# A change to a kernel

A Trainium2 kernel in raw Bass. Each change is traced through the code before it is run; then its result is given, and at the end why.

## The inputs

From the reference program:

~~~python
D_MODEL = 1024
BATCH = 1
SEQ = 1024
DEPTH = 2
DEC_BATCH = 8
DEC_SEQ = 8
PAST_LEN = 4096
PAGE_SIZE = 128
HEAD_DIM = 64
GMLP_HEADS = 8
GMLP_WIDTH = GMLP_HEADS * HEAD_DIM
CHUNK = 128
ATTN_HEADS = 8
KV_HEADS = 2
GQA_GROUP = ATTN_HEADS // KV_HEADS
ATTN_WIDTH = ATTN_HEADS * HEAD_DIM
KV_WIDTH = KV_HEADS * HEAD_DIM
WINDOW = 128
ROPE_THETA = 10000.0
MIX_WIDTH = GMLP_WIDTH + ATTN_WIDTH
IN_WIDTH = 2 * GMLP_WIDTH + ATTN_WIDTH + 2 * KV_WIDTH
D_FF = 2816
CONV_WIDTH = 3
LN_EPS = 1e-5
DEEPNORM_ALPHA = (2.0 * DEPTH) ** 0.25
DEEPNORM_BETA = (8.0 * DEPTH) ** -0.25
NEG_INF = -1e30
kernel_name = "hybrid_gmlp_swa_sink_convffn_deepnorm_step"
_drawn_inputs = setup_inputs
def setup_inputs(seed: int = 0) -> dict:
    key = jax.random.key(seed)
    ks = jax.random.split(key, 24)
    def nrm(k, shape, scale):
        return jax.random.normal(k, shape, jnp.float32) * scale
    return {
        "x_prompt": nrm(ks[0], (BATCH, SEQ, D_MODEL), 1.0),
        "x_sample": nrm(ks[1], (DEC_BATCH, DEC_SEQ, D_MODEL), 1.0),
        "cache_swa_k": nrm(ks[2], (DEPTH, DEC_BATCH, WINDOW, KV_HEADS, HEAD_DIM), 1.0),
        "cache_swa_v": nrm(ks[3], (DEPTH, DEC_BATCH, WINDOW, KV_HEADS, HEAD_DIM), 1.0),
        "cache_conv": nrm(ks[4], (DEPTH, DEC_BATCH, CONV_WIDTH - 1, 2 * D_FF), 1.0),
        "w_in": nrm(ks[5], (DEPTH, D_MODEL, IN_WIDTH), D_MODEL ** -0.5),
        "gmlp_ln_g": 1.0 + nrm(ks[6], (DEPTH, GMLP_HEADS, HEAD_DIM), 0.02),
        "gmlp_ln_b": nrm(ks[7], (DEPTH, GMLP_HEADS, HEAD_DIM), 0.02),
        "w_spatial": nrm(ks[8], (DEPTH, GMLP_HEADS, CHUNK, CHUNK), 0.5 * CHUNK ** -0.5),
        "b_spatial": 1.0 + nrm(ks[9], (DEPTH, GMLP_HEADS, CHUNK), 0.02),
        "attn_sinks": nrm(ks[10], (DEPTH, ATTN_HEADS), 0.5),
        "w_out": nrm(ks[11], (DEPTH, MIX_WIDTH, D_MODEL), MIX_WIDTH ** -0.5 * DEEPNORM_BETA),
        "ln1_g": 1.0 + nrm(ks[12], (DEPTH, D_MODEL), 0.02),
        "ln1_b": nrm(ks[13], (DEPTH, D_MODEL), 0.02),
        "w_up": nrm(ks[14], (DEPTH, D_MODEL, 2 * D_FF), D_MODEL ** -0.5),
        "conv_w": nrm(ks[15], (DEPTH, CONV_WIDTH, 2 * D_FF), CONV_WIDTH ** -0.5),
        "conv_b": nrm(ks[16], (DEPTH, 2 * D_FF), 0.02),
        "w_down": nrm(ks[17], (DEPTH, D_FF, D_MODEL), D_FF ** -0.5 * DEEPNORM_BETA),
        "ln2_g": 1.0 + nrm(ks[18], (DEPTH, D_MODEL), 0.02),
        "ln2_b": nrm(ks[19], (DEPTH, D_MODEL), 0.02),
    }
def setup_inputs(seed=0):
    import zlib
    import numpy as np
    out = dict(_drawn_inputs(seed))
    spreads = {}
    factors = {'gmlp_ln_g': 2.733,
     'gmlp_ln_b': 2.867,
     'b_spatial': 8.0,
     'attn_sinks': 8.0,
     'conv_b': 6.132}
    for name, (base, spread) in spreads.items():
        noise = np.random.default_rng([zlib.crc32(name.encode()), seed]).standard_normal(out[name].shape)
        drawn = base * np.exp(spread * noise) if base else spread * noise
        out[name] = __import__('jax').numpy.asarray(drawn.astype(out[name].dtype))
    for name, factor in factors.items():
        out[name] = (out[name] * factor).astype(out[name].dtype)
    return out
~~~

## The kernel

This version passes the check below. Parts that the changes do not touch are left out, as marked.

~~~python
from contextlib import ExitStack
import numpy as np
import concourse.bass as bass
from concourse import mybir
F32 = mybir.dt.float32
F32R = mybir.dt.float32r
ACT = mybir.ActivationFunctionType
ALU = mybir.AluOpType
AX = mybir.AxisListType
P = 128
D, SEQ, DEPTH, DB, DS = 1024, 1024, 2, 8, 8
HD, HEADS, KV, WINDOW, PAST = 64, 8, 2, 128, 4096
DFF = 2816
NS = DB * DS
T = SEQ + NS
KD = D // P
HK = KD // 2
NB = SEQ // P
HT = SEQ // 2
HS = NS // 2
HW_ = HT + HS
CH = [(0, 384), (384, 768), (768, T)]
INT = 14
NZ = 10
# ... lines 25 to 27 left out
T_ZV, T_K, T_V, T_ZU, T_Q = 0, 4, 5, 6, 10
# ... lines 29 to 31 left out
SCALE = HD ** -0.5
# ... lines 33 to 42 left out
OUTU = len(G3) * KD
# ... lines 44 to 58 left out
        at = 1 if b == 0 else GM_V * (b - 1) + 5
    elif step == GM_V:
        at = GM_V * (b + 1) + (0 if last else 1)
    elif step <= 4 or last:
        at = GM_V * b + step
    else:
        at = GM_V * b + step + 1
# ... lines 66 to 100 left out
M_OPS = [(4, 8, 0, 3), (0, 4, 0, 3), (0, 8, 3, 4), (0, 8, 4, 5), (0, 8, 5, 8), (0, 8, 8, 9)]
M_AT = {0: (16, 0), 1: (16, P), 2: (16, 2 * P), 3: (0, 0), 4: (16, 3 * P), 5: (0, P), 6: (0, 2 * P), 7: (0, 3 * P), 8: (16, 0)}
X_TURN = (4, 6, 8)
def trunk(nc, x_prompt, x_sample, cache_k, cache_v, cache_conv, w_in, gmlp_g, gmlp_b, w_spatial,
# ... lines 105 to 108 left out
    with ctx:
        base = 16512
        cursor = [base]
        def at(name, shape, off, dt=F32):
            return nc.alloc_sbuf_tensor_at(name, shape, dt, offset=off)
# ... lines 114 to 125 left out
        ident = new("ident", [P, P])
        mask_off = cursor[0]
        mask = new("mask", [P, 3, 2 * P])
# ... lines 129 to 153 left out
        assert h_off + INT * T * 4 <= end, (h_off + INT * T * 4, end)
# ... lines 155 to 169 left out
        hT = at("hT", [P, INT, T], h_off)
# ... lines 171 to 174 left out
        zst = at("zst", [P, 4, P], f_off + 10240)
        cb = at("cb", [P, HEADS * HD], f_off + 12288)
        sq = at("sq", [P, HEADS * HD], f_off + 14336)
        BD = at("BD", [NS, HEADS, NS], f_off + 16384)
# ... lines 179 to 189 stand in the diff
        wsraw = at("wsraw", [P, HEADS, P], h_off + 13 * 4352)
        Sb = at("Sb", [P, HEADS, 2 * P], f_off)
        pTb = at("pTb", [P, 2, HEADS, P], f_off + 8192)
        kvs = at("kvs", [NS, 2 * P], a_off + 12800)
        ktok = at("ktok", [P, P], a_off + 8704)
# ... lines 195 to 200 left out
        vnew = at("vnew", [DS, DB, P], a_off + 4352)
        mix = hT[:, MIX:MIX + KD, :]
# ... lines 203 to 220 left out
        z_scr = nc.dram_tensor("z_scr", [T, D], F32, kind="Internal").ap()
        y_scr = nc.dram_tensor("y_scr", [T, D], F32, kind="Internal").ap()
        a_scr = nc.dram_tensor("a_scr", [FT, P, CV], F32, kind="Internal").ap()
        ps = ctx.enter_context(nc.psum_tensor("ps", [P, 8, 512], F32))
# ... lines 225 to 231 stand in the diff
                  "wu_landed0 wu_landed1 u_hi u_lop u_lov u_sum u_p snap_g up_mv up_in "
                  "u_u2 u_c11 u_u3 u_v u_c22 u_c21 u_c12 tap_g tap_u cv_g1 cv_g cv_u1 cv_u gelu prod a_out0 a_out1 "
                  "rows_pe rows_ev rows_out wd_landed0 wd_landed1 wd_landed2 wd_landed3 ar_landed0 ar_landed1 ar_landed2 ar_landed3 "
                  "d_hi d_lo a_hi a_lo d_used d_done gain_landed xp1 xp ln_y1 ln_y y_out0 y_out1 y_out2").split():
            S[n] = ctx.enter_context(nc.semaphore(n))
        def after(eng, name, count):
            if count > 0:
                eng.wait_ge(S[name], count)
# ... lines 240 to 254 left out
        def rows_of(t):
            return slice(P * t, P * t + tokens(t))
# ... lines 257 to 262 left out
        def m_part(op, low):
            k0, k1, t0, t1 = M_OPS[op]
            q = 8 * low
            row, col = M_AT[t0]
            return mrow[:, row + q + k0:row + q + k1, col:col + tokens(t0) * (t1 - t0)]
# ... lines 268 to 270 left out
        def block_of(f, b):
            s0 = (2 + 2 * f) % 4
            which, k0 = {B_11: (0, 0), B_12: (0, HK), B_S2: (0, 0), B_S1: (1, 0), B_22: (1, HK), B_S3: (1, HK), B_S4: (0, HK)}[b]
            return wblk[s0 + which][:, k0:k0 + HK, :]
# ... lines 275 to 281 left out
        def first_cols(t):
            return slice(max(HS, P * (t - HK)), P * (t - HK) + P)
# ... lines 284 to 288 left out
        def wc_count(l, c):
# ... lines 290 to 292 left out
            mine = [m for m in range(OUTU) if (m + 2) % 4 == slot]
# ... lines 294 to 298 left out
        def _(sp):
            sp.dma_start(ident[:], c_ident).then_inc(S["id_landed"], 16)
# ... lines 301 to 326 left out
            def up_cols(l, f):
                s0 = (2 + 2 * f) % 4
                if f == 0:
                    sp.wait_ge(S["w_lo"], l * WIO + INT + OUTU - 2)
                elif f == 1:
                    sp.wait_ge(S["w_lo"], l * WIO + INT + OUTU)
# ... lines 333 to 355 left out
            def x_rows(l, t):
                i, n = slot_of(0, t), CORD.index(t)
                if l == 0:
                    src = x_prompt[0, rows_of(t), :] if t < NB else x_sample.rearrange("b t d -> (b t) d")
                else:
                    sp.wait_ge(S[f"y_out{t % 3}"], 16 * (l * 3 - 3 + t // 3 + 1))
                    src = y_scr[rows_of(t), :]
# ... lines 363 to 368 left out
            def z_rows(l, t):
                i = slot_of(0, t)
                sp.wait_ge(S["ln_z"], c_n(l, t) + 1)
                sp.dma_start(z_scr[rows_of(t), :], rzc[i][0:tokens(t), :]).then_inc(S[f"z_out{i}"], 16)
            def z_back(l, t):
# ... lines 374 to 379 left out
                sp.dma_start(rzd[t % 3][0:tokens(t), :], z_scr[rows_of(t), :]).then_inc(S[f"rz_landed{t % 3}"], 16)
# ... lines 381 to 386 left out
            def y_rows(l, t):
                sp.wait_ge(S["ln_y"], l * NTOK + t + 1)
                if l < DEPTH - 1:
                    dst = y_scr[rows_of(t), :]
                else:
                    dst = y_prompt[0, rows_of(t), :] if t < NB else y_sample.rearrange("b t d -> (b t) d")
# ... lines 393 to 404 left out
            for b in range(NB + 1):
                if b >= XS:
                    sp.wait_ge(S["x_tr"], b - XS + 1)
                src = x_prompt[0, rows_of(b), :] if b < NB else x_sample.rearrange("b t d -> (b t) d")
# ... lines 409 to 411 left out
            def body(l):
# ... lines 413 to 418 left out
                for dst, src in ((mask[:], c_mask), (smask[:], c_smask), (selS[0:HEADS, :], c_sel)):
# ... lines 420 to 441 left out
                sp.dma_start(cosT[:], c_cos).then_inc(S["cs_landed"], 16)
                sp.dma_start(sinT[:], c_sin).then_inc(S["cs_landed"], 16)
# ... lines 444 to 447 left out
                sp.wait_ge(S["in_ev"], l * NZ + 5)
                for qd in range(4):
                    o = 32 * (qd ^ 1)
                    sp.dma_start(swk[32 * qd:32 * qd + 32, :], hT[o:o + 32, T_K, :]).then_inc(S["k_sw"], 16)
                pair_in(l, 5)
                sp.wait_ge(S["g_dve"], gm_at(l * (NB + 1), NB, 9))
                sp.dma_start(o_gv[l].rearrange("b t h d -> (b t) (h d)"), cb[0:NS, :]).then_inc(S["gv_out"], 16)
# ... lines 455 to 461 stand in the diff
                                     hT[o:o + 32, T_Q:T_Q + 4, rows_of(b)]).then_inc(S[f"q_sw{b % 2}"], 16)
                sp.wait_ge(S["in_ev"], l * NZ + 10)
                for b in range(2):
                    swap_q(b)
# ... lines 466 to 478 left out
                sp.wait_ge(S["gv_out"], 16 * (l + 1))
# ... lines 480 to 484 left out
                sp.dma_start(o_vp[l, 0].rearrange("s k d -> s (k d)"), vring[:, (NB - 1) % 2, :]).then_inc(S["kv_out"], 16)
# ... lines 486 to 498 left out
                for g in range(3):
                    for kk in range(KD):
                        c = KD * (g + 1) + kk
                        if c < OUTU:
                            out_row(l, c)
                        elif c < OUTU + 2:
                            up_cols(l, c - OUTU)
# ... lines 506 to 546 left out
            sp.wait_ge(S["gv_out"], 16 * DEPTH)
# ... lines 548 to 552 left out
        def _(pool):
            pool.memset(zero2[:], 0.0)
            pool.memset(epsT[:], EPS).then_inc(S["pad_ok"], 1)
            def lo_in(l, j):
                slot = j % 4
                pool.wait_ge(S["w_hi"], l * WIO + j + 1)
                pool.tensor_tensor(wl[j % 2][:], wraw[slot // 2][:, :, 128 * (slot % 2):128 * (slot % 2) + 128],
                                   wh[j % 2][:].bitcast(F32), ALU.subtract).then_inc(S["w_lo"], 1)
            def lo_out(l, c):
                pool.wait_ge(S["w_hi"], l * WIO + INT + c + 1)
                if c >= 2:
# ... lines 564 to 569 stand in the diff
            def sum_up(l, f, b):
                n = 4 * (l * FT + f)
                a11, a12, a21, a22 = (block_of(f, q) for q in (B_11, B_12, B_S1, B_22))
                if b == B_S1:
                    pool.wait_ge(S[f"wu_landed{f % 2}"], 32 * (l * (FT // 2) + f // 2 + 1))
                    pool.tensor_tensor(a21, a21, a22, ALU.add).then_inc(S["u_sum"], 1)
# ... lines 576 to 586 left out
            def residual(l, t):
# ... lines 588 to 590 left out
                pool.tensor_tensor(rz, rz, gain[0][0:tokens(t), :], ALU.mult).then_inc(S["xp1"], 1)
                pool.wait_ge(S["xp1"], l * NTOK + t + 1)
                pool.tensor_tensor(rz, rz, gain[1][0:tokens(t), :], ALU.add).then_inc(S["xp"], 1)
            def body(l):
                for j in range(2, 4):
                    lo_in(l, j)
                if l:
                    pool.wait_ge(S["d_done"], l * NTOK)
                pool.wait_ge(S["par_tr"], l + 1)
                pool.memset(BD[:], 0.0).then_inc(S["bd_zero"], 1)
                lo_in(l, 4)
                pool.wait_ge(S["wt_ev"], l + 1)
# ... lines 603 to 611 stand in the diff
                for b in (B_S1, B_S2, B_S4):
                    sum_up(l, 0, b)
                for b in (B_S2, B_S1, B_22):
                    lo_up(l, 0, b)
# ... lines 616 to 626 left out
                if l < DEPTH - 1:
                    lo_in(l + 1, 0)
                    lo_in(l + 1, 1)
            lo_in(0, 0)
            lo_in(0, 1)
# ... lines 632 to 634 left out
        def _(act):
            def hi_in(l, j):
# ... lines 637 to 641 left out
                if j >= 2:
                    act.wait_ge(S["in_done"], l * 3 * INT + (5 if j == 2 else 3 * (j - 1)))
# ... lines 644 to 647 left out
            def hi_out(l, c):
                act.wait_ge(S[f"wc_landed{(c + 2) % 4}"], wc_count(l, c))
                if c < 2:
                    act.wait_ge(S["in_done"], l * 3 * INT + 39 + 3 * c)
                else:
                    act.wait_ge(S["w_lo"], l * WIO + INT + c - 1)
# ... lines 654 to 656 left out
            def x_hi(l, t):
                act.wait_ge(S["x_tr"], l * NTOK + t + 1)
                src = x_bank(l, t).rearrange("p b (k t) -> p b k t", t=P)[:, :, :, 0:tokens(t)]
                act.activation(xh[:, :, rows_of(t)].rearrange("p (b k) t -> p b k t", b=2), src, ACT.Copy).then_inc(S["x_hi"], 1)
            def m_hi(l, op):
                k0, k1, t0, t1 = M_OPS[op]
                if op == 0:
                    act.wait_ge(S["in_done"], (l + 1) * 3 * INT)
# ... lines 665 to 674 left out
                act.activation(m_part(op, 0), mix[:, k0:k1, P * t0:P * t0 + tokens(t0) * (t1 - t0)], ACT.Copy).then_inc(S["m_hi"], 1)
# ... lines 676 to 684 left out
            def turned(l, t):
                act.wait_ge(S["z_tr"], c_n(l, t) + 1)
                for k in range(HK):
                    e = act.activation(mix[:, k, rows_of(t)], ps[:, 6, P * k:P * k + tokens(t)],
                                       ACT.Identity, scale=lnp[:, k:k + 1], bias=lnp[:, 8 + k:9 + k])
                e.then_inc(S["xf_ev"], 1)
            def operand_hi(l, t, part):
# ... lines 692 to 700 left out
                if t < HK:
                    act.activation(ba[:, 0:8, HS + P * t:HS + P * t + P], mix[:, :, rows_of(t)], ACT.Copy).then_inc(S["xo_hi"], 1)
                elif t < NB and part < 2:
                    cols, q = first_cols(t), 8 * part
                    act.wait_ge(S["t_sum"], ts_n(l, t, 1 + 2 * part))
                    act.activation(bt[:, 4 + q:12 + q, cols], btf[:, 24 + q:32 + q, cols], ACT.Copy).then_inc(S["xo_hi"], 1)
                elif t < NB:
                    act.activation(bt[:, 0:4, P * (t - HK):P * (t - HK) + P], mix[:, HK:KD, rows_of(t)], ACT.Copy).then_inc(S["xo_hi"], 1)
                elif part == 0:
                    act.activation(ba[:, 0:8, 0:HS], mix[:, :, SEQ:SEQ + HS], ACT.Copy).then_inc(S["xo_hi"], 1)
                elif part == 1:
                    act.wait_ge(S["t_sum"], ts_n(l, t, 7))
                    for cols in (slice(0, HS), slice(HT, HW_)):
                        e = act.activation(bt[:, 4:20, cols], btf[:, 24:40, cols], ACT.Copy)
# ... lines 715 to 745 left out
            def moves(l, f):
# ... lines 747 to 757 left out
                act.activation(x[:, :, C0:HS], zero2[:].unsqueeze(1).to_broadcast([P, 2, 2]), ACT.Copy).then_inc(S["up_in"], 1)
# ... lines 759 to 797 left out
            def body(l):
                def evac_in(p, c):
# ... lines 800 to 805 left out
                    act.wait_ge(S["in_done"], l * 3 * INT + (2 * c + p + 1 if p < 2 else 3 * p + c + 1))
                    e = act.activation(hT[:, t, a:b], ps[:, 3 * (p % 2) + c, 0:b - a], ACT.Gelu if t < 4 else ACT.Copy)
                    if c == 2:
                        e.then_inc(S["in_ev"], 1)
# ... lines 810 to 824 left out
                for b in range(NB + 1):
                    q = tokens(b)
                    n = l * (NB + 1) + b
                    act.wait_ge(S["g_dve"], gm_at(l * (NB + 1), b, 4))
                    act.activation(sq[0:q, :], cb[0:q, :], ACT.Square).then_inc(S["g_act"], 1)
                    act.wait_ge(S["g_dve"], gm_at(l * (NB + 1), b, 5))
                    act.activation(gst[0:q, 2, :], gst[0:q, 1, :], ACT.Sqrt, bias=epsT[0:q, 0:1], scale=1.0 / HD)\
                        .then_inc(S["g_act"], 1)
                    for u in (2 * b, 2 * b + 1):
                        evac_in(4 + u // 3, u % 3)
                def zu_evac(u):
                    z, (a, b) = u // 3, CH[u % 3]
                    act.wait_ge(S["in_done"], l * 3 * INT + 30 + u + 1)
                    act.activation(hT[:, T_ZU + z, a:b], ps[:, u % 2, 0:b - a], ACT.Copy).then_inc(S["zu_ev"], 1)
# ... lines 839 to 849 left out
                act.wait_ge(S["gv_out"], 16 * (l + 1))
# ... lines 851 to 854 left out
                for b in range(NB):
                    n = l * NB + b
                    for hf in range(2):
                        if hf and b:
                            o_evac(b - 1)
                        act.wait_ge(S["a_neg"], 2 * n + hf + 1)
# ... lines 861 to 863 left out
                        act.activation(ast[:, 4, 4 * hf:4 * hf + 4], ast[:, 2, 4 * hf:4 * hf + 4], ACT.Exp).then_inc(S["a_exp"], 1)
# ... lines 865 to 983 left out
        def _(dve):
# ... lines 985 to 989 left out
            def m_lo(l, op):
                k0, k1, t0, t1 = M_OPS[op]
# ... lines 992 to 994 left out
            def summed(l, which, t):
# ... lines 996 to 1003 left out
                dve.scalar_tensor_tensor(out=rz[0:q, :].rearrange("p (b n) -> p b n", n=512), in0=rz[0:q, :].rearrange("p (b n) -> p b n", n=512),
                                         scalar=ALPHA, in1=ps[0:q, 2 * i:2 * i + 2, :], op0=ALU.mult, op1=ALU.add).then_inc(S["ln_r"], 1)
# ... lines 1006 to 1011 left out
            def scaled(l, which, t):
# ... lines 1013 to 1015 left out
                if which == 0:
                    dve.wait_ge(S["ln_rs"], n + 1)
                    dve.scalar_tensor_tensor(out=nmr[0:q, i, :], in0=mv[0:q, i, 0:1], scalar=-1.0, in1=rst[0:q, i, :],
                                             op0=ALU.mult, op1=ALU.mult).then_inc(S["ln_nm"], 1)
# ... lines 1020 to 1034 left out
            def sum_third(l, t):
                cols = first_cols(t)
                right = slice(HT + cols.start, HT + cols.stop)
                dve.tensor_tensor(btf[:, 32:36, cols], mix[:, HK:KD, right], mix[:, 0:HK, right], ALU.subtract).then_inc(S["t_sum"], 1)
            def operand_sums(l, t):
                if t < NB:
                    cols = first_cols(t)
# ... lines 1042 to 1059 left out
            def operand_lo(l, t, part):
                dve.wait_ge(S["xo_hi"], xo_n(l, t, part))
                if t < HK:
                    cols = slice(HS + P * t, HS + P * t + P)
                    dst, src, hi = ba[:, 8:16, cols], mix[:, :, rows_of(t)], ba[:, 0:8, cols]
                elif t < NB and part < 2:
                    cols, q = first_cols(t), 8 * part
                    dst, src, hi = bt[:, 24 + q:32 + q, cols], btf[:, 24 + q:32 + q, cols], bt[:, 4 + q:12 + q, cols]
                elif t < NB:
                    cols = slice(P * (t - HK), P * (t - HK) + P)
# ... lines 1070 to 1072 left out
                elif part == 1:
                    cols = slice(HT, HW_)
                    dve.tensor_tensor(bt[:, 24:40, cols], btf[:, 24:40, cols], bt[:, 4:20, cols].bitcast(F32), ALU.subtract)
                    cols = slice(0, HS)
# ... lines 1077 to 1098 left out
            def joined(l, f, out):
# ... lines 1100 to 1104 left out
                if out == "c11":
                    dve.wait_ge(S["snap_g"], n + 1)
                    dve.tensor_tensor(g1, first(f), done(B_12), ALU.add).then_inc(S["u_c11"], 1)
                elif out == "u2":
                    dve.tensor_tensor(u1, first(f), done(B_S2), ALU.add).then_inc(S["u_u2"], 1)
                elif out == "v":
                    dve.wait_ge(S["u_u2"], n + 1)
                    dve.tensor_tensor(g2, u1, done(B_S1), ALU.add).then_inc(S["u_v"], 1)
                elif out == "u3":
                    dve.wait_ge(S["u_v"], n + 1)
                    dve.tensor_tensor(u1, u1, done(B_S3), ALU.add).then_inc(S["u_u3"], 1)
                elif out == "c22":
                    dve.wait_ge(S["u_v"], n + 1)
                    dve.tensor_tensor(u2, g2, done(B_S3), ALU.add).then_inc(S["u_c22"], 1)
                elif out == "c21":
                    dve.wait_ge(S["u_u3"], n + 1)
                    dve.tensor_tensor(u1, u1, done(B_22), ALU.add).then_inc(S["u_c21"], 1)
                else:
                    dve.wait_ge(S["u_c22"], n + 1)
                    dve.tensor_tensor(g2, g2, done(B_S4), ALU.add).then_inc(S["u_c12"], 1)
# ... lines 1125 to 1140 left out
            def product(l, f):
# ... lines 1142 to 1144 left out
                dve.tensor_tensor(hg[f % 2][:], hg[f % 2][:], hu[:], ALU.mult).then_inc(S["prod"], 1)
            def rows_evac(l, f):
                dve.wait_ge(S["rows_pe"], l * FT + f + 1)
                if f % 2 == 0:
                    after(dve, "rows_out", 96 * (l * (FT // 2) + f // 2))
# ... lines 1150 to 1168 left out
            def body(l):
# ... lines 1170 to 1178 left out
                dve.tensor_scalar(nsinkp[:], ps[:, 6, 480:481], -1.0, None, ALU.mult)
                dve.tensor_scalar(nsink[:], sinkb[:], -1.0, None, ALU.mult).then_inc(S["par_ev"], 1)
                dve.wait_ge(S["wt_tr"], l + 1)
                dve.tensor_copy(Wt[:], ps[:, 6:8, :].rearrange("p b (h t) -> p (b h) t", t=P)).then_inc(S["wt_ev"], 1)
                dve.wait_ge(S["in_ev"], l * NZ + 4)
                gd = S["g_dve"]
                def heads(x):
                    return x.rearrange("p (h d) -> p h d", d=HD)
                def gm(b, step):
                    q = tokens(b)
                    n = l * (NB + 1) + b
                    blk = hT[:, T_ZV:T_ZV + 4, b * P:b * P + q]
                    tok = cb[0:q, :]
                    pz = heads(ps[0:q, 6, :])
                    def behind(st):
                        dve.wait_ge(S["g_dve"], gm_at(l * (NB + 1), b, st))
                    def bc(x):
                        return x.unsqueeze(2).to_broadcast([q, HEADS, HD])
                    if step == 1:
                        e = dve.tensor_copy(zst[:, :, 0:q], blk)
                    elif step == 2:
                        dve.wait_ge(S["g_pe"], 2 * n + 1)
                        e = dve.tensor_reduce(out=gst[0:q, 0, :], in_=pz, op=ALU.add, axis=AX.X)
                    elif step == 3:
                        behind(2)
                        e = dve.tensor_scalar(gst[0:q, 0, :], gst[0:q, 0, :], -1.0 / HD, None, ALU.mult)
                    elif step == 4:
                        behind(3)
                        e = dve.tensor_tensor(heads(tok), pz, bc(gst[0:q, 0, :]), ALU.add)
                    elif step == 5:
                        dve.wait_ge(S["g_act"], 2 * n + 1)
                        e = dve.tensor_reduce(out=gst[0:q, 1, :], in_=heads(sq[0:q, :]), op=ALU.add, axis=AX.X)
                    elif step == 6:
                        dve.wait_ge(S["g_act"], 2 * n + 2)
                        e = dve.reciprocal(gst[0:q, 2, :], gst[0:q, 2, :])
                    elif step == 7:
                        behind(6)
                        e = dve.tensor_tensor(heads(tok), heads(tok), bc(gst[0:q, 2, :]), ALU.mult)
                    elif step == 8:
                        behind(7)
                        e = dve.tensor_tensor(tok, tok, gB[0:q, :], ALU.mult)
                    elif step == 9:
                        behind(8)
                        e = dve.tensor_tensor(tok, tok, bB[0:q, :], ALU.add)
                    else:
                        dve.wait_ge(S["g_pe"], 2 * n + 2)
                        if b < NB:
                            e = dve.tensor_tensor(blk, ps[:, 7, :].rearrange("p (j t) -> p j t", t=P), bT[:], ALU.add)
                        else:
                            for j in range(4):
                                f_ = ps[:, 7, 0:4 * NS].rearrange("p (j b t) -> p j b t", b=DB, t=DS)[:, j]
                                b_ = bT[:, j, 0:DS].unsqueeze(1).to_broadcast([P, DB, DS])
                                e = dve.tensor_tensor(blk[:, j, :].rearrange("p (b t) -> p b t", t=DS), f_, b_, ALU.add)
# ... lines 1232 to 1243 left out
                dve.wait_ge(S["k_sw"], 64 * (l + 1))
                dve.wait_ge(S["cs_landed"], 32 * (l + 1))
                kT = hT[:, T_K, :]
                dve.tensor_tensor(kT, kT, cosT[:], ALU.mult).then_inc(S["k_rot"], 1)
                dve.tensor_tensor(swk[:], swk[:], sinT[:], ALU.mult).then_inc(S["k_rot"], 1)
# ... lines 1249 to 1277 stand in the diff
                    dve.wait_ge(S["a_max"], k + 1)
                    dve.scalar_tensor_tensor(out=ast[:, 1, hs], in0=ast[:, 0, hs], scalar=-1.0, in1=nsink[:, hs],
                                             op0=ALU.mult, op1=ALU.min).then_inc(S["a_m"], 1)
                    dve.wait_ge(S["a_m"], k + 1)
                    dve.tensor_tensor(ast[:, 2, hs], ast[:, 1, hs], sinkb[:, hs], ALU.add).then_inc(S["a_neg"], 1)
                def softmax_out(b, hf):
                    k, hs = 2 * (l * NB + b) + hf, slice(4 * hf, 4 * hf + 4)
                    dve.wait_ge(S["a_exp"], k + 1)
                    dve.tensor_tensor(ast[:, 5, hs], ast[:, 3, hs], ast[:, 4, hs], ALU.add).then_inc(S["a_den"], 1)
                    dve.wait_ge(S["a_den"], k + 1)
                    dve.reciprocal(ast[:, 5, hs], ast[:, 5, hs]).then_inc(S["a_rd"], 1)
                    dve.wait_ge(S["a_rd"], k + 1)
                    dve.tensor_tensor(Sb[:, hs, :], Sb[:, hs, :], ast[:, 5, hs].unsqueeze(2).to_broadcast([P, 4, 2 * P]), ALU.mult)\
                        .then_inc(S["a_nrm"], 1)
                def gate(pair):
                    dve.wait_ge(S["zu_gelu"], 2 * l + pair + 1)
# ... lines 1294 to 1300 stand in the diff
                    softmax_in(b, 1)
# ... lines 1302 to 1309 stand in the diff
                    softmax_out(b, 1)
                m_lo(l, 0)
                dve.wait_ge(S["kv_tr"], l + 1)
                dve.tensor_copy(ktok[:], ps[:, 7, P:2 * P]).then_inc(S["kv_ev"], 1)
                m_lo(l, 1)
                sd = S["s_dve"]
                qs = qr[0][:, 0:2, :].rearrange("p a c -> p (a c)").rearrange("p (b j t) -> p j b t", j=4, t=DS)
# ... lines 1317 to 1321 left out
                dve.tensor_copy(kcT[:, :, P:P + DS], hT[:, T_K, SEQ:T].rearrange("p (b t) -> p b t", t=DS)).then_inc(sd, 1)
                dve.wait_ge(S["q_sw0"], (l * 5 + 5) * 64)
                for j in range(4):
                    q_in = hT[:, T_Q + j, SEQ:T].rearrange("p (b t) -> p b t", t=DS)
                    e = dve.tensor_tensor(qs[:, j], q_in, cosT[:, SEQ:T].rearrange("p (b t) -> p b t", t=DS), ALU.mult)
                e.then_inc(sd, 1)
                dve.tensor_tensor(swq[0][:, :, 0:NS], swq[0][:, :, 0:NS], sinT[:, SEQ:T].unsqueeze(1).to_broadcast([P, 4, NS]), ALU.mult)\
                    .then_inc(sd, 1)
                s_after(3)
                dve.tensor_tensor(qs, qs, seqs(swq[0][:, :, 0:NS]), ALU.add).then_inc(sd, 1)
# ... lines 1332 to 1345 left out
                dve.scalar_tensor_tensor(out=Ss[:], in0=src, scalar=SCALE, in1=smask[:].unsqueeze(1).to_broadcast([P, 4, P + DS]),
                                         op0=ALU.mult, op1=ALU.add).then_inc(sd, 1)
# ... lines 1348 to 1350 left out
                dve.scalar_tensor_tensor(out=sst[:, 1, :], in0=sst[:, 0, :], scalar=-1.0, in1=nsinkp[:].to_broadcast([P, 4]),
                                         op0=ALU.mult, op1=ALU.min).then_inc(sd, 1)
                s_after(12)
                dve.tensor_tensor(sst[:, 2, :], sst[:, 1, :], sinkp[:].to_broadcast([P, 4]), ALU.add).then_inc(sd, 1)
                dve.wait_ge(S["s_act"], 2 * l + 1)
                dve.tensor_tensor(sst[:, 5, :], sst[:, 3, :], sst[:, 4, :], ALU.add).then_inc(sd, 1)
# ... lines 1357 to 1359 left out
                dve.tensor_tensor(Ss[:], Ss[:], sst[:, 5, :].unsqueeze(2).to_broadcast([P, 4, P + DS]), ALU.mult).then_inc(sd, 1)
# ... lines 1361 to 1446 left out
        def _(pe):
# ... lines 1448 to 1454 left out
            def turn_x(l, t):
# ... lines 1456 to 1467 left out
                for k in range(KD):
                    e = pe.transpose(bank[:, k // 4, P * (k % 4):P * (k % 4) + q], src[0:q, P * k:P * k + P], ident[0:q, 0:q])
                e.then_inc(S["x_tr"], 1)
            def turn_z(l, t):
                n, q = c_n(l, t), tokens(t)
                pe.wait_ge(S["ln_z"], n + 1)
                after(pe, "xf_ev", n)
                after(pe, "xf_dv", n)
                for k in range(KD):
                    e = pe.transpose(ps[:, 6 + k // 4, P * (k % 4):P * (k % 4) + q], rzc[slot_of(0, t)][0:q, P * k:P * k + P], ident[0:q, 0:q])
# ... lines 1478 to 1486 left out
            def body(l):
# ... lines 1488 to 1509 left out
                def in_chunk(p, c):
                    if c == 0:
                        pe.wait_ge(S["w_lo"], l * WIO + p + 1)
                        if p >= 2:
                            pe.wait_ge(S["in_ev"], l * NZ + p - 1)
# ... lines 1515 to 1529 left out
                for f in range(UPT):
                    e = pe.transpose(ps[:, 6 + f // 22, 20 * (f % 22):20 * (f % 22) + 20], rows[0:20, P * f:P * f + P], ident[0:20, 0:20])
                pe.transpose(ps[:, 6, 440:472], lnraw[0:32, :], ident[0:32, 0:32])
# ... lines 1533 to 1537 left out
                for h in range(HEADS):
                    e = pe.transpose(ps[:, 6 + h // 4, P * (h % 4):P * (h % 4) + P], wsraw[:, h, :], ident[:])
                e.then_inc(S["wt_tr"], 1)
                for b in range(NB + 1):
# ... lines 1542 to 1544 left out
                    pe.wait_ge(S["g_dve"], gm_at(l * (NB + 1), b, 1))
                    for j in range(4):
                        e = pe.transpose(ps[0:q, 6, P * j:P * j + P], zst[:, j, 0:q], ident[:])
                    e.then_inc(S["g_pe"], 1)
# ... lines 1549 to 1554 left out
                    pe.wait_ge(S["g_dve"], gm_at(l * (NB + 1), b, 9))
# ... lines 1556 to 1560 left out
                    e.then_inc(S["g_pe"], 1)
                def zu(u):
                    if u % 3 == 0:
                        pe.wait_ge(S["w_lo"], l * WIO + 10 + u // 3 + 1)
                    if u < 2:
                        pe.wait_ge(S["in_ev"], l * NZ + 9)
                    else:
                        pe.wait_ge(S["zu_ev"], l * 12 + u - 1)
# ... lines 1569 to 1587 stand in the diff
                        k = 4 * (l * NB + b) + 2 * hf + sl
                        after(pe, "a_ptev", k - 1 if b or hf else 4 * l * NB)
                        for i in range(4):
                            e = pe.transpose(ps[:, 4 + sl, P * i:P * i + P], Sb[:, 4 * hf + i, P * sl:P * sl + P], ident[:])
                        e.then_inc(S["pe_tr"], 1)
                def values(b):
                    n = l * NB + b
                    pe.wait_ge(S["a_ptev"], 4 * n + 4)
                    pe.wait_ge(S["a_vr"], n + 1)
                    after(pe, "a_oev", n)
# ... lines 1598 to 1609 stand in the diff
                    for u in range(ZAT[b], ZAT[b + 1]):
                        zu(u)
                    if b < NB - 1:
                        values_in(b + 1)
                        scores(b + 1, 0)
                    turned(b, 0)
                    turned(b, 1)
# ... lines 1617 to 1623 stand in the diff
                    pe.wait_ge(S["a_oev"], (l + 1) * NB)
                    pe.transpose(ps[0:NS, 6, 0:P], hT[:, T_K, SEQ:T], ident[:])
                    pe.transpose(ps[0:NS, 6, P:2 * P], hT[:, T_V, SEQ:T], ident[:])
                    for b in range(4):
                        e = pe.transpose(ps[0:DS, 7, P * b:P * b + P], hT[:, T_V, SEQ + DS * b:SEQ + DS * b + DS], ident[:])
                    e.then_inc(sp_, 1)
                def samp_turn2():
                    pe.wait_ge(S["kvc_landed"], 32 * (l + 1))
                    pe.wait_ge(S["s_dve"], 18 * l + 6)
                    for b in range(4, DB):
                        pe.transpose(ps[0:DS, 6, P * (b - 4):P * (b - 4) + P], hT[:, T_V, SEQ + DS * b:SEQ + DS * b + DS], ident[:])
                    for b in range(4):
                        e = pe.transpose(ps[:, 7, P * b:P * b + P], kraw[:, b, :], ident[:])
                    e.then_inc(sp_, 1)
                def samp_keys():
                    pe.wait_ge(S["s_dve"], 18 * l + 7)
                    for b in range(4, DB):
                        e = pe.transpose(ps[:, 6, P * (b - 4):P * (b - 4) + P], kraw[:, b, :], ident[:])
                    e.then_inc(sp_, 1)
                def samp_scores():
                    pe.wait_ge(S["s_dve"], 18 * l + 9)
                    for g in range(4):
                        for u in range(4):
                            b, kv = 2 * g + u // 2, u % 2
                            o = 64 * kv
                            e = nc.tensor.matmul(ps[32 * u:32 * u + 32, 6 + g // 2, 256 * (g % 2):256 * (g % 2) + P + DS],
                                                 qr[0][o:o + 64, b // 4, 32 * (b % 4):32 * (b % 4) + 32], kcT[o:o + 64, b, :], start=True, stop=True)
                    e.then_inc(sp_, 1)
                def samp_turned():
                    pe.wait_ge(S["s_dve"], 18 * l + 16)
                    for g in range(4):
                        pe.transpose(ps[:, 6, P * g:P * g + P], Ss[:, g, 0:P], ident[:])
                        e = pe.transpose(ps[0:DS, 7, P * g:P * g + P], Ss[:, g, P:P + DS], ident[:])
# ... lines 1657 to 1668 left out
                def out_hi(c):
                    pe.wait_ge(S["w_hi"], l * WIO + INT + c + 1)
                    return rh[c % 2]
                def out_lo(c):
                    pe.wait_ge(S["w_lo"], l * WIO + INT + c + 1)
# ... lines 1674 to 1681 left out
                pe.wait_ge(S["a_sm"], 2 * NB * (l + 1))
# ... lines 1683 to 1805 left out
def constants():
# ... lines 1807 to 1811 left out
    cosT = np.concatenate([cos] * 4, axis=0).astype(np.float32)
    sinT = np.concatenate([-sin, sin] * 2, axis=0).astype(np.float32)
# ... lines 1814 to 1817 left out
    mask = np.stack([np.concatenate([cur, prev], 1), np.concatenate([prev, cur], 1), np.concatenate([cur, none], 1)],
# ... lines 1819 to 1821 left out
    ident = np.eye(P, dtype=np.float32)
# ... lines 1823 to 1847 left out
~~~

## The check

Each version is built for the chip and then run in the instruction-level simulator with its race detector on. The run must end, and the outputs must be finite and agree with the reference within bounds. A version can fail by a data race, a semaphore race, a deadlock, NaN or inf, wrong values, a read of memory that it has not written, or a refusal by the build. The simulator fills memory that was never written with NaN and refuses most reads of bytes that still belong to an earlier tile.

## Change 1, to the kernel above

~~~diff
--- before.py
+++ after.py
@@ -179,11 +179,9 @@
         a_off = f_off + 18432
         cosT = at("cosT", [P, T], a_off)
         sinT = at("sinT", [P, T], a_off + 4352)
-        kring = at("kring", [P, 2, P], a_off + 8704)
         vring = at("vring", [P, 2, P], a_off + 9728)
         qr = [at(f"qr{i}", [P, 4, P], a_off + 10752 + 2048 * i) for i in range(2)]
         swq = [at(f"swq{i}", [P, 4, P], a_off + 14848 + 2048 * i) for i in range(2)]
-        vst = at("vst", [P, P], a_off + 18944)
         swk = at("swk", [P, T], a_off + 8704)
         rows = at("rows", [32, UPT * P], f_off + 14336)
         xin = [at(f"xin{i}", [P, D], f_off + 4096 * i) for i in range(XS)]
@@ -225,7 +223,7 @@
         S = {}
         for n in ("id_landed const_landed x_landed0 x_landed1 x_landed2 x_landed3 x_tr x_hi x_lo par_landed cs_landed bd_landed bd_zero par_tr "
                   "par_ev wt_tr wt_ev wt_ok wa_landed0 wa_landed1 w_hi w_lo in_done in_ev zu_ev zu_gelu gated "
-                  "g_dve g_pe g_act gv_out k_sw k_rot q_sw0 q_sw1 a_pre a_sm a_max a_m a_neg a_vr a_exp a_den a_rd a_nrm "
+                  "g_dve g_pe g_act gv_out k_sw k_rot q_sw0 q_sw1 q_rot a_sm a_max a_m a_neg a_vr a_exp a_den a_rd a_nrm "
                   "a_ptev a_oev pe_vtr pe_s pe_tr pe_pv kv_tr kv_ev kv_out kvc_landed s_pe s_dve s_act s_out c_out pad_ok "
                   "m_hi m_lo wc_landed0 wc_landed1 wc_landed2 wc_landed3 c_hused c_used c_done rz_landed0 rz_landed1 rz_landed2 "
                   "ln_r ln_bn ln_ag ln_sd ln_rs ln_nm ln_z z_tr xf_ev xf_dv z_out0 z_out1 z_out2 t_sum xo_hi xo_lo "
@@ -455,7 +453,7 @@
                 pair_in(l, 6)
                 def swap_q(b):
                     if b >= 2:
-                        sp.wait_ge(S["a_pre"], (l * NB + b - 2) * 5 + 5)
+                        sp.wait_ge(S["q_rot"], 3 * (l * NB + b - 2) + 3)
                     for qd in range(4):
                         o = 32 * (qd ^ 1)
                         sp.dma_start(swq[b % 2][32 * qd:32 * qd + 32, :, 0:tokens(b)],
@@ -564,6 +562,20 @@
                     name, count = used_c(l, c - 2)
                     pool.wait_ge(S[name], count)
                 pool.tensor_tensor(rl[c % 2][:], wrow[(c + 2) % 4][:], rh[c % 2][:].bitcast(F32), ALU.subtract).then_inc(S["w_lo"], 1)
+            def rotate(l, b):
+                n, p = l * NB + b, b % 2
+                cols = slice(b * P, b * P + P)
+                if b == 0:
+                    pool.wait_ge(S["in_ev"], l * NZ + 10)
+                    pool.wait_ge(S["cs_landed"], 32 * (l + 1))
+                if b >= 2:
+                    pool.wait_ge(S["pe_s"], 2 * (n - 2) + 2)
+                pool.tensor_tensor(qr[p][:], hT[:, T_Q:T_Q + 4, cols], cosT[:, cols].unsqueeze(1).to_broadcast([P, 4, P]), ALU.mult)\
+                    .then_inc(S["q_rot"], 1)
+                pool.wait_ge(S[f"q_sw{p}"], (l * (5 - p) + b // 2 + 1) * 64)
+                pool.tensor_tensor(swq[p][:], swq[p][:], sinT[:, cols].unsqueeze(1).to_broadcast([P, 4, P]), ALU.mult).then_inc(S["q_rot"], 1)
+                pool.wait_ge(S["q_rot"], 3 * n + 2)
+                pool.tensor_tensor(qr[p][:], qr[p][:], swq[p][:], ALU.add).then_inc(S["q_rot"], 1)
             def lo_up(l, f, b):
                 pool.wait_ge(S["u_hi"], 7 * (l * FT + f) + SPLIT.index(b) + 1)
                 pool.tensor_tensor(bl[b][:], block_of(f, b), bh[b][:].bitcast(F32), ALU.subtract).then_inc(S["u_lop"], 1)
@@ -603,9 +615,19 @@
                 pool.wait_ge(S["bd_zero"], l + 1)
                 pool.affine_select(out=Wt[:], in_=Wt[:], compare_op=ALU.is_ge, fill=0.0, base=0,
                                    pattern=[[0, HEADS], [1, P]], channel_multiplier=-1).then_inc(S["wt_ok"], 1)
-                for j in range(5, INT):
+                for j in range(5, INT - 2):
                     lo_in(l, j)
-                for c in range(OUTU):
+                for b in range(3):
+                    rotate(l, b)
+                lo_in(l, INT - 2)
+                for b in range(3, 5):
+                    rotate(l, b)
+                lo_in(l, INT - 1)
+                for b in range(5, 7):
+                    rotate(l, b)
+                lo_out(l, 0)
+                rotate(l, NB - 1)
+                for c in range(1, OUTU):
                     lo_out(l, c)
                 lo_up(l, 0, B_11)
                 lo_up(l, 0, B_12)
@@ -1249,29 +1271,14 @@
                 dve.wait_ge(S["k_rot"], 3 * l + 2)
                 dve.tensor_tensor(kT, kT, swk[:], ALU.add).then_inc(S["k_rot"], 1)
                 dve.wait_ge(S["k_rot"], 3 * l + 3)
-                dve.memset(kring[:, 1, :], 0.0)
                 dve.memset(vring[:, 1, :], 0.0)
-                def pre(b):
-                    n, p = l * NB + b, b % 2
-                    cols = slice(b * P, b * P + P)
-                    ap_ = S["a_pre"]
-                    after(dve, "pe_s", 2 * n)
-                    dve.tensor_copy(kring[:, p, :], hT[:, T_K, cols]).then_inc(ap_, 1)
-                    after(dve, "pe_vtr", n)
-                    dve.tensor_copy(vst[:], hT[:, T_V, cols]).then_inc(ap_, 1)
-                    dve.tensor_tensor(qr[p][:], hT[:, T_Q:T_Q + 4, cols], cosT[:, cols].unsqueeze(1).to_broadcast([P, 4, P]), ALU.mult)\
-                        .then_inc(ap_, 1)
-                    dve.wait_ge(S[f"q_sw{p}"], (l * (5 - p) + b // 2 + 1) * 64)
-                    dve.tensor_tensor(swq[p][:], swq[p][:], sinT[:, cols].unsqueeze(1).to_broadcast([P, 4, P]), ALU.mult).then_inc(ap_, 1)
-                    dve.wait_ge(S["a_pre"], 5 * n + 4)
-                    dve.tensor_tensor(qr[p][:], qr[p][:], swq[p][:], ALU.add).then_inc(ap_, 1)
                 def softmax_in(b, hf):
                     n, hs = l * NB + b, slice(4 * hf, 4 * hf + 4)
                     k = 2 * n + hf
                     dve.wait_ge(S["pe_s"], k + 1)
                     after(dve, "pe_tr", 2 * k - 2 if b else 4 * n)
                     dve.scalar_tensor_tensor(out=Sb[:, hs, :], in0=ps[:, 2:4, :].rearrange("p b (h k) -> p (b h) k", k=2 * P),
-                                             scalar=SCALE, in1=mask[:, b % 2 if b else 2, :].unsqueeze(1).to_broadcast([P, 4, 2 * P]),
+                                             scalar=SCALE, in1=mask[:, 1 if b else 2, :].unsqueeze(1).to_broadcast([P, 4, 2 * P]),
                                              op0=ALU.mult, op1=ALU.add).then_inc(S["a_sm"], 1)
                     dve.wait_ge(S["a_sm"], k + 1)
                     dve.tensor_reduce(out=ast[:, 0, hs], in_=Sb[:, hs, :], op=ALU.max, axis=AX.X).then_inc(S["a_max"], 1)
@@ -1294,7 +1301,6 @@
                     dve.wait_ge(S["g_dve"], (l + 1) * (NB + 1) * GM_V)
                     zu = hT[:, T_ZU + 2 * pair:T_ZU + 2 * pair + 2, :]
                     dve.tensor_tensor(zu, zu, hT[:, T_ZV + 2 * pair:T_ZV + 2 * pair + 2, :], ALU.mult).then_inc(S["gated"], 1)
-                pre(0)
                 for b in range(NB):
                     n = l * NB + b
                     softmax_in(b, 0)
@@ -1302,8 +1308,6 @@
                     dve.wait_ge(S["pe_vtr"], n + 1)
                     after(dve, "pe_pv", n)
                     dve.tensor_copy(vring[:, b % 2, :], ps[:, 7, 0:P]).then_inc(S["a_vr"], 1)
-                    if b < NB - 1:
-                        pre(b + 1)
                     if b in (3, 7):
                         gate(b // 4)
                     softmax_out(b, 0)
@@ -1569,19 +1573,19 @@
                     chunk(u // 3, u % 3, u % 2)
                 def scores(b, hf):
                     n = l * NB + b
-                    pe.wait_ge(S["a_pre"], 5 * n + 5)
+                    pe.wait_ge(S["q_rot"], 3 * n + 3)
+                    k0 = P * max(b - 1, 0)
                     after(pe, "a_sm", 2 * n + hf)
                     for j in range(2 * hf, 2 * hf + 2):
                         for kv in range(KV):
                             o = 64 * kv
                             e = nc.tensor.matmul(ps[:, 2 + kv, 256 * (j % 2):256 * (j % 2) + 2 * P], qr[b % 2][o:o + 64, j, :],
-                                                 kring[o:o + 64, :, :], start=True, stop=True)
+                                                 hT[o:o + 64, T_K, k0:k0 + 2 * P], start=True, stop=True)
                     e.then_inc(S["pe_s"], 1)
                 def values_in(b):
                     n = l * NB + b
-                    pe.wait_ge(S["a_pre"], 5 * n + 2)
                     after(pe, "a_vr", n)
-                    pe.transpose(ps[:, 7, 0:P], vst[:], ident[:]).then_inc(S["pe_vtr"], 1)
+                    pe.transpose(ps[:, 7, 0:P], hT[:, T_V, rows_of(b)], ident[:]).then_inc(S["pe_vtr"], 1)
                 def turned(b, hf):
                     pe.wait_ge(S["a_nrm"], 2 * (l * NB + b) + hf + 1)
                     for sl in range(2):
@@ -1598,12 +1602,13 @@
                     for kv in range(KV):
                         o = 64 * kv
                         for sl in range(2):
-                            e = nc.tensor.matmul(ps[o:o + 64, 6, :], vring[:, sl, o:o + 64],
+                            e = nc.tensor.matmul(ps[o:o + 64, 6, :], vring[:, (b - 1 + sl) % 2 if b else sl, o:o + 64],
                                                  pTb[:, sl, 4 * kv:4 * kv + 4, :], start=(sl == 0), stop=(sl == 1))
                     e.then_inc(S["pe_pv"], 1)
                 zu(0)
                 zu(1)
                 values_in(0)
+                pe.wait_ge(S["k_rot"], 3 * (l + 1))
                 scores(0, 0)
                 scores(0, 1)
                 for b in range(NB):
@@ -1617,7 +1622,7 @@
                     if b < NB - 1:
                         scores(b + 1, 1)
                     values(b)
-                pe.transpose(ps[:, 7, P:2 * P], kring[:, (NB - 1) % 2, :], ident[:]).then_inc(S["kv_tr"], 1)
+                pe.transpose(ps[:, 7, P:2 * P], hT[:, T_K, rows_of(NB - 1)], ident[:]).then_inc(S["kv_tr"], 1)
                 sp_ = S["s_pe"]
                 def samp_turn():
                     pe.wait_ge(S["kv_ev"], l + 1)
~~~

### Trace

1. Diff hunks in order.
 - Layout: `kring` (a_off+8704) and `vst` (a_off+18944) go. `swk` still starts at a_off+8704.
 - Semaphores: `a_pre` becomes `q_rot`.
 - SP `swap_q`: for b >= 2 it waits `q_rot` at `3 * (l * NB + b - 2) + 3`.
 - Pool: new `rotate(l, b)` writes `qr`, `swq` and reads hT `T_Q`, `cosT`, `sinT`.
 - Pool body: rotates 0-2 after `lo_in` 11, 3-4 after 12, 5-6 after 13, 7 after `lo_out(l, 0)`.
 - DVE: `pre` goes, the kring memset goes, and the mask index becomes 1 for b >= 1.
 - DVE loop: both calls of `pre` go.
 - PE `scores`: keys come from hT `T_K` at k0..k0+256. `values_in` transposes hT `T_V` and loses its `a_pre` wait.
 - PE `values`: vring slot is `(b - 1 + sl) % 2`. A `k_rot` wait is put before `scores(0, 0)`.
 - PE: `kv_tr` transposes hT directly.

2. Key windows and masks. For b=0, k0=0 and the columns are blocks 0 and 1. Mask 2 is `[cur, none]`, so block 1 is hidden. For b=1, k0=0 gives blocks 0, 1 with mask 1 `[prev, cur]`. For b=7, k0=768 gives 768..1024, inside SEQ. The mask order matches in every trip.

3. Value slots. b=0: sl=0 takes slot 0 (block 0), sl=1 takes slot 1, zeroed by `dve.memset(vring[:, 1, :], 0.0)`. b=1: slots 0, 1 hold blocks 0, 1. b=4: (3)%2=1 holds block 3, slot 0 holds block 4. b=7: slot 0 is block 6, slot 1 is block 7. These match the key order.

4. `q_rot` counts. Each rotate adds 3, all on Pool. Rotate n ends at 3n+3, and its own wait is 3n+2 before the add. `scores` waits 3n+3. `swap_q(8)` in layer 0 waits 3*6+3=21, after block 6 has consumed `swq[0]`. `q_sw0` has five swaps per layer and `q_sw1` four, so `(l * (5 - p) + b // 2 + 1) * 64` counts correctly. The Pool operands are SBUF and fp32, so no PSUM rule is touched.

5. Pool stalls: could they deadlock? Rotate 2 waits `pe_s` 2, given by `scores(0, 0)` and `scores(0, 1)`. Those need q_rot 3 and k_rot 3, while `zu(0)` and `zu(1)` need w_lo 11, which Pool raised before rotate 0. Rotate 4 waits pe_s 6, from `scores(2, 1)`. Whether the zu units issued before that need w_lo 13 only depends on `ZAT`, which is left out. Lo_in 12 precedes rotates 3-4, so w_lo 13 is available. No cycle shows in the printed lines.

6. What does rotate 0 overwrite? `qr[0]` lies at a_off+10752..12800 and `qr[1]` at 12800..14848. `swk` is [P, 1088] fp32, 4352 bytes, at a_off+8704..13056. It covers all of `qr[0]` and the first 256 bytes of `qr[1]`. DVE still reads it in `dve.tensor_tensor(swk[:], swk[:], sinT[:], ALU.mult)` and in `kT, kT, swk[:], ALU.add`. Formerly `pre(0)` ran on DVE behind `dve.wait_ge(S["k_rot"], 3 * l + 3)`.

7. What orders Pool behind those reads? Rotate 0 waits `in_ev` l*NZ+10 and `cs_landed`. The tenth `in_ev` comes from ACT's evacuation of p=9, c=2, in the trip b=8 (u=17). Before it ACT has waited only for g_dve at step 5 of block 8. DVE then still has steps 6 to 10 of block 8, the `k_sw` wait and three key operations to do. `cs_landed` is only the table DMA. Pool's preceding `lo_in(l, 11)` waits w_hi 12; hi_in(11) asks in_done for 30 of the layer, again only PE input products. Its exact place in ACT is left out, but it must precede `scores(0, 0)`, which needs q_rot 3.

8. The scores' `k_rot` wait is on PE, and Pool meets the first `pe_s` wait only at rotate 2. So rotate 0 and rotate 1 write `qr[0]` and `qr[1]` with nothing printed ordering them after DVE's use of `swk`. The engines run independent streams, as the Trainium skill's architecture page says, and unsynchronised access to the same memory is a hazard. This is a data race on SBUF.

9. PE `values_in(0)`. It writes `ps[:, 7, 0:P]` and has only `after(pe, "a_vr", n)`, which is nothing at l=0, b=0. The removed `a_pre` wait stood behind DVE's whole gm sequence. Does anything else protect bank 7? DVE step 10 of block 8 reads `ps[:, 7, 0:4 * NS]`, 256 columns, after g_pe 2n+2. PE next issues `zu(0)` and `zu(1)`: waits are w_lo 11 and in_ev 9 of the layer. Neither implies g_dve step 10. The new `k_rot` wait comes after `values_in(0)`.

10. So the transpose can overwrite columns 0..127 of bank 7 while or before DVE takes block 8's gated values. The Trainium skill's PSUM page says that a TensorE write and a VectorE read on one bank and quadrant at once collide, and asks for semaphore guarding by bank. This second place is also unordered. The two zu chunks may cover the gap in time, yet they supply no edge.

11. Remaining places. `values_in(b)` for b >= 1 has a_vr n, so the previous bank 7 read is done. vring reuse is held by `after(dve, "pe_pv", n)`. The `kv_tr` source is hT `T_K`, finished at k_rot. The sample's DVE write of `qs` into `qr[0]` follows all of DVE's pe_s waits. These close.

12. Weighing. The index arithmetic and counts hold. Two orders that the removed DVE block carried are gone: Pool's `qr` writes against live `swk`, and PE's bank 7 write against gm step 10. Either unordered pair should be reported before any output comparison. Wrong values would be the later consequence. The forecast is a data race in layer 0, at the first rotation or the first value transpose.

Verdict before the run: it fails with a data race (chance of passing: 4 in 100).

### Result

The version failed with a data race.

~~~text
RaceCondition: Single-core race (core 0)
WRITE(qr0_120) without proper synchronization with prior op WRITE(swk_124) which is DVE instruction #111, but this WRITE is only synchronized with DVE instructions through #101.
Prior Instruction I-6818 : DVE TensorTensor out=[dt.float32@swk_124_set:[[1088, 128], [1, 1088]]] in=[dt.float32@swk_124_set:[[1088, 128], [1, 1088]], dt.float32@sinT_118_set:[[1088, 128], [1, 1088]]] op=AluOpType.mult  update:S[k_rot]++1
Current Instruction I-1842 :  PL TensorTensor wait:S[cs_landed]>=32 out=[dt.float32@qr0_120_set:[[512, 128], [1, 512]]] in=[dt.float32@hT_108_set+10880:[[15232, 128], [1088, 4], [1, 128]], dt.float32@cosT_117_set:[[1088, 128], [0, 4], [1, 128]]] op=AluOpType.mult  update:S[q_rot]++1
~~~

## Trying a fix

Steps 6 to 8 found this: `qr0_120`, written by Pool's I-1842 behind `cs_landed` 32, overlaps `swk_124`, written by DVE #111 (I-6818); Pool is ordered only through DVE #101. Pool needs `k_rot` at 3(l+1). Step 9's unordered bank 7 transpose needs that wait earlier on PE.

~~~diff
--- before.py
+++ after.py
@@ -569,4 +569,5 @@
                     pool.wait_ge(S["in_ev"], l * NZ + 10)
                     pool.wait_ge(S["cs_landed"], 32 * (l + 1))
+                    pool.wait_ge(S["k_rot"], 3 * (l + 1))
                 if b >= 2:
                     pool.wait_ge(S["pe_s"], 2 * (n - 2) + 2)
@@ -1608,6 +1609,6 @@
                 zu(0)
                 zu(1)
+                pe.wait_ge(S["k_rot"], 3 * (l + 1))
                 values_in(0)
-                pe.wait_ge(S["k_rot"], 3 * (l + 1))
                 scores(0, 0)
                 scores(0, 1)
~~~

The third `k_rot` increment follows DVE's last read of `swk` and its block 8 gating, so both Pool's `qr` writes and PE's first value transpose become ordered. DVE reaches it with `w_lo` counts that Pool raised before rotate 0, so no cycle shows. The remaining risk is a hidden stall: Pool's `lo_in` 13 or `lo_out` 0 before rotations 5 and 7 depends on `ZAT` and ACT's order, both left out. Passing is likely. Chance of passing: 78 in 100.

The patched version passed the check.

The run confirms that the two hunks together pass; it was not run on a chip. The patch cures the fault: Pool's first write of `qr` now follows DVE's last read of `swk`. Rotations 0 and 1 write bytes of `swk`, so their overlap with DVE's key rotation was never allowed. The first value transpose now also waits for the key rotation, which is more than DVE's step 10 alone asks. No run left the `values_in(0)` hunk out, so it is not proven necessary. The kept `cs_landed` wait is now redundant, since DVE takes it before `k_rot`.

## Why change 1 failed

Unordered accesses to the same bytes race if at least one of them writes, whichever tensor names they go by. The rule is the message's, and the architecture page of the Trainium skill calls such access a real hazard. In the passing kernel `pre(0)` wrote `qr[0]` on DVE itself, so program order behind the wait for `k_rot` at `3 * l + 3` protected `swk`. The engines run in parallel and the bytes are the same, so a chip could rotate K with overwritten data; not run.

The trace in hindsight. Steps 6 to 8 decided it, and step 7's order fits the message: with step 5 of block 8 as #101, the printed DVE instructions reach the `swk` product at #111. Step 9's second fault, PE's `values_in(0)` writing bank 7 with no edge to DVE's step 10 read, is not named by this message. The patched version does not have it, because `k_rot` is now waited for before `values_in(0)` and follows step 10 on DVE. That it would have been reported alone is likely, not run, and rests on the left-out body of `chunk` adding no wait that reaches step 10. Step 5 left `ZAT` open; the pass settles that this order does not deadlock in the simulator. Step 7 rested partly on the unprinted place of `hi_in(11)`; #101 shows that it added no later DVE edge.

To carry over. When work moves from one engine to another, list every buffer whose bytes overlap what it reads or writes and every PSUM bank that a removed wait guarded, and find the semaphore that replaces the old engine's program order and each removed wait.
